# A change to a kernel

A Trainium2 kernel in raw Bass. Each change is traced through the code before it is run; then its result is given, and at the end why.

## The inputs

From the reference program:

~~~python
D_MODEL = 1024
BATCH = 1
SEQ = 512
DEPTH = 1
GRID_W = 64
CTX_LEN = 256
NA_HEADS = 8
NA_HEAD_DIM = 64
NA_WIDTH = NA_HEADS * NA_HEAD_DIM
NA_KH = 8
NA_KW = 16
NA_QB_W = 16
NA_KB_W = NA_QB_W + NA_KW
NA_NCB = GRID_W // NA_QB_W
HG_HEADS = 4
HG_DK = 128
HG_WIDTH = HG_HEADS * HG_DK
HG_CHUNK = 64
MIX_WIDTH = NA_WIDTH + HG_WIDTH
IN_COLS = 3 * NA_WIDTH + 5 * HG_WIDTH
PEER_HEADS = 8
PEER_NKEYS = 128
PEER_EXPERTS = PEER_NKEYS * PEER_NKEYS
PEER_TOPK = 16
PEER_DQ = 256
PEER_BLOCK = 128
N_MOD = 6
EPS = 1e-6
DEPTH_2 = 2
BLOCK = 128
RET_HEADS = 4
RET_DIM = 128
SB_HEADS = 8
SB_DIM = 64
DIFF_HEADS = 8
DIFF_DIM = 64
REL_BUCKETS = 32
REL_MAX_DIST = 128
D_FF = 2816
CONV_W = 3
ALPHA = (2 * DEPTH_2) ** 0.25
BETA = (8 * DEPTH_2) ** -0.25
LN_EPS = 1e-5
ROPE_BASE = 10000.0
RET_W = RET_HEADS * RET_DIM
SB_W = SB_HEADS * SB_DIM
EVEN_IN = 4 * RET_W + 3 * SB_W
EVEN_SPLITS = [RET_W, 2 * RET_W, 3 * RET_W, 4 * RET_W, 4 * RET_W + SB_W, 4 * RET_W + 2 * SB_W]
def setup_inputs(seed=0):
    out = dict(first_inputs(seed))
    for name, value in second_inputs(seed + 1).items():
        if name != "x":
            out[name + "_2"] = value
    return out
def setup_inputs(seed=0):
    import zlib
    import numpy as np
    out = dict(_drawn_inputs(seed))
    spreads = {}
    factors = {'b_mod': 4.555,
     'norm1': 4.495,
     'norm2': 13.128,
     'na_rpb': 8.0,
     'hg_lb': 4.556,
     'hg_norm': 5.717,
     'lam_q1_2': 8.0,
     'lam_k1_2': 8.0,
     'lam_q2_2': 42.44,
     'lam_k2_2': 33.528,
     'subln_g_2': 27.516,
     'conv_b_2': 6.339}
    for name, (base, spread) in spreads.items():
        noise = np.random.default_rng([zlib.crc32(name.encode()), seed]).standard_normal(out[name].shape)
        drawn = base * np.exp(spread * noise) if base else spread * noise
        out[name] = jnp.asarray(drawn.astype(out[name].dtype))
    for name, factor in factors.items():
        out[name] = (out[name] * factor).astype(out[name].dtype)
    return out
~~~

## The kernel

This version passes the check below. Parts that the changes do not touch are left out, as marked.

~~~python
from contextlib import ExitStack
import concourse.bass as bass
import numpy as np
from concourse import mybir
F32 = mybir.dt.float32
F32R = mybir.dt.float32r
U32 = mybir.dt.uint32
U8 = mybir.dt.uint8
ALU = mybir.AluOpType
ACT = mybir.ActivationFunctionType
AX = mybir.AxisListType
P = 128
D = 1024
KT = D // P
S = 512
C = 256
# ... lines 17 to 23 left out
PEER_HEADS, NKEYS, TOPK = 8, 128, 16
SLOTS = PEER_HEADS * TOPK
TT = S // P
RET_HEADS, SB_HEADS, DIFF_HEADS = 4, 8, 8
D_FF = 2816
FT = D_FF // P
# ... lines 30 to 35 left out
BLK = 8
NSLOT = 4
NROW = 8
PARTS = [(0, 0, SLOTS // 2), (0, SLOTS // 2, SLOTS)] + [(j, 0, SLOTS) for j in range(1, TT)]
# ... lines 40 to 47 left out
FIRST, NCHUNK = {}, 0
for _name, _n in SECTIONS:
    FIRST[_name] = NCHUNK
# ... lines 51 to 61 left out
for _name, _tiles in [("h1", KT), ("hc", KT), ("mix1", KT), ("h2", KT), ("x2", KT), ("mix2", KT), ("x3", KT), ("x4", KT),
                      ("mix3", KT), ("x5", KT)]:
# ... lines 64 to 74 left out
def build(nc, t):
    ctx = ExitStack()
    place = {}
    with ctx:
# ... lines 79 to 83 left out
        def over(name, dt, shape=None, column=0):
            offset, whole = place[name]
            return nc.alloc_sbuf_tensor_at(f"{name}_{'r' if dt == F32R else 'f'}{column}", shape or whole, dt,
                                           offset=offset + 4 * column)
        def sem(name):
            return ctx.enter_context(nc.semaphore(name))
        RING = sb("RING", [P, NSLOT, BLK * P])
        RHI = sb("RHI", [P, NSLOT, BLK * P], F32R)
        XL, XC = sb("XL", [P, KT, S]), sb("XC", [P, KT, C])
        HL, HC = sb("HL", [P, KT, S]), sb("HC", [P, KT, C])
        AR = sb("AR", [P, 30720])
        PAR = sb("PAR", [P, NPAR])
        IDN, ONES = sb("IDN", [P, P]), sb("ONES", [P, P])
# ... lines 97 to 100 left out
        STAT = sb("STAT", [P, S])
        SMALL = sb("SMALL", [P, 256])
        RLO, HL_R, HC_R, XC_R = (over(n, F32R) for n in ("RING", "HL", "HC", "XC"))
# ... lines 104 to 106 left out
        def bank(b, a=0, n=512):
            return PS[:, b * 512 + a:b * 512 + a + n]
# ... lines 109 to 115 left out
        chunk_used = sem("chunk_used")
        phase = sem("phase_done")
        dve_step, act_step, pool_step = sem("vector_step"), sem("scalar_step"), sem("gpsimd_step")
        w_high, w_split = sem("chunk_high_parts"), sem("chunk_split")
        x_split = sem("activations_split")
        norm_out = sem("norm_out")
        s_out = sem("output_written")
        def barrier(eng, n):
            eng.drain().then_inc(phase, 1)
            eng.wait_ge(phase, 4 * n)
        def passing(eng, n):
            eng.drain().then_inc(phase, 1)
        class Steps:
            def __init__(self, eng, s):
                self.eng, self.s, self.n = eng, s, 0
            def done(self, ins):
                ins.then_inc(self.s, 1)
                self.n += 1
            def wait(self):
                self.eng.wait_ge(self.s, self.n)
# ... lines 136 to 154 left out
        MIX = ar(23552, 4096).rearrange("p (a b) -> p a b", a=8)
        EW = ar(27648, 3072)
        SQ = ar(0, 6144)
        def parts_at(a, n=KT):
            return over("AR", F32R, [P, n, S], a)
        over_mix = parts_at(23552)
        H1S, HCS, H2S = (over_mix, HL_R), (XC_R, HC_R), (parts_at(8192), parts_at(12288))
        MIXS, X2S, X4S = (parts_at(8192), over_mix), (over_mix, HL_R), (parts_at(16384), parts_at(20480))
        XFS = (parts_at(22528), parts_at(26624))
        FACTS = (parts_at(0, FT), parts_at(FT * S, FT))
# ... lines 165 to 169 left out
        FULL = ar(FT * S, FT * S).rearrange("p (a b) -> p a b", a=FT)
# ... lines 171 to 192 left out
        NEGMAX, ROWSUM, ROWINV = (SMALL[:, 32 * j:32 * j + 32] for j in range(3))
        B = HLF[:, 0:3072]
# ... lines 195 to 213 left out
        GATE, RAW, GA = XCF[:, 512:1024], XCF[:, 1024:1536], XCF[:, 1536:2048]
        ROWS_UV = [ar(4096 + 2 * D * j, 2 * D) for j in range(6)] + [
            RHI_F[:, 2 * j:2 * j + 2, :].rearrange("p a b -> p (a b)") for j in range(2)]
        WEIGHT = HCF[:, 1152:1664]
# ... lines 218 to 222 left out
        COS, SIN = ar(18432, 512), ar(18944, 512)
        DECAY = four(19456)
        PAST, NPAST, NTRI, NONE = (ar(21504 + 128 * j, 128) for j in range(4))
        SDEC = NP_
        RO = EW[:, 0:2048].rearrange("p (a b) -> p a b", a=4)
        RSQ = HLF[:, 0:2048].rearrange("p (a b) -> p a b", a=4)
# ... lines 229 to 240 stand in the diff
        ctx_sq, ctx_sum, ctx_root, ctx_scaled = sem("ctx_sq"), sem("ctx_sum"), sem("ctx_root"), sem("ctx_scaled")
        n1 = {"use": 0, **{k: sem(f"n1_{k}") for k in ("sq", "sum", "root", "scaled")}}
        rms_sems = {k: sem(f"rms_{k}") for k in ("res", "sq", "sum", "root", "scaled")}
        n2, nf = ({"use": j, **rms_sems} for j in range(2))
        ln_sems = {k: sem(f"ln_{k}") for k in ("res", "sq", "sum", "root", "scaled", "mean", "dev")}
        ln = [{"use": j, **ln_sems} for j in range(4)]
        def after(eng, s, key, n, per):
            eng.wait_ge(s[key], s["use"] * per + n)
        v_turned = sem("v_turned")
        proj = [sem(f"proj{j}_evacuated") for j in range(3)]
        na = {k: sem(f"na_{k}") for k in ("bias", "s", "max", "exp", "p", "t", "pt", "av", "o", "inv")}
        lb_ready = sem("lower_bound_ready")
        hg_sems = {k: sem(f"hg_{k}") for k in ("f", "lf", "ready", "qe", "at", "d", "e", "qk", "a", "p", "kd", "kt",
                                               "kz", "u")}
        hg = [{"use": d, **hg_sems} for d in range(2)]
        ho = {k: sem(f"ho_{k}") for k in ("o", "sq", "sum", "root")}
        wq_evac, ht_full, ht_evac = sem("wq_evacuated"), sem("ht_full"), sem("ht_evacuated")
        pk_s, pk_sc, pk_top, pk_exp, pk_idx = (sem(f"pk_{k}") for k in ("s", "sc", "top", "exp", "idx"))
        uv_copied, uv_copied_late = sem("peer_uv_copied"), sem("peer_uv_copied_late")
        row_landed = [sem(f"row_landed{j}") for j in range(NROW)]
        row_used, dotted = sem("rows_used"), sem("rows_dotted")
        gelu, weight_ready, gate_ready = sem("gelu"), sem("weight_ready"), sem("gate_ready")
        diag_ready, po_evac, po_t = sem("diag_ready"), sem("po_evacuated"), sem("po_transposed")
        strip_split = sem("strips_split")
        rt = {k: sem(f"rt_{k}") for k in ("s", "d", "av", "o", "sum", "dev", "sq", "var", "root")}
        sb_const = sem("sb_constants_ready")
# ... lines 267 to 274 stand in the diff
        nc_block = ctx.enter_context(nc.Block())
        @nc_block.sync
        def _(sp):
            sp.dma_start(XL[:], t["xl"]).then_inc(s_in, 16)
            sp.dma_start(PAR[:], t["par"]).then_inc(s_in, 16)
            sp.dma_start(XC[:], t["xc"]).then_inc(s_in, 16)
            sp.dma_start(IDN[:], t["ident"]).then_inc(s_in, 16)
            sp.dma_start(ONES[:], t["ones"]).then_inc(s_in, 16)
            for c in range(FIRST["rq"]):
                if c >= NSLOT:
                    sp.wait_ge(chunk_used, c - NSLOT + 1)
                sp.dma_start(RING[:, c % NSLOT, :], t["wstream"][c]).then_inc(w_landed[c % NSLOT], 16)
                for i in COPIES_AFTER.get(c, ()):
                    copy_rows(sp, i, uv_copied)
            with sp.Fori(FIRST["rq"] // NSLOT, NCHUNK // NSLOT) as g:
# ... lines 290 to 296 stand in the diff
        def _(pool):
            steps = Steps(pool, pool_step)
            pool.dma_start(BT, t["na_bias"]).then_inc(s_bt, 16)
            barrier(pool, 1)
            barrier(pool, 2)
            pool.dma_start(XCF, t["level_masks"]).then_inc(s_hm, 16)
# ... lines 303 to 315 left out
            for d in range(2):
# ... lines 317 to 319 left out
                for y in range(14):
# ... lines 321 to 325 left out
                    lo, hi = slice(0, m), slice(m, 2 * m)
# ... lines 327 to 330 left out
                    pool.tensor_tensor(ev[:, :, ks], ref, bv[:, :, ks], ALU.subtract).then_inc(s["d"], 1)
                after(pool, s, "qk", 14, 14)
                bu, last = B.rearrange("p (u s) -> p u s", u=24), (P - 1 if d == 0 else 0)
                pool.tensor_tensor(EW.rearrange("p (u s) -> p u s", u=24),
                                   bu[:, :, last:last + 1].to_broadcast([P, 24, P]), bu,
                                   ALU.subtract).then_inc(s["d"], 1)
# ... lines 337 to 342 left out
            pool.wait_ge(chunk_used, FIRST["wq"] + 16)
            pool.wait_ge(pk_s, 16)
            for i, (tt, lo, hi) in enumerate(PARTS):
                pool.wait_ge(pk_idx, i + 1)
                for j in range(lo, hi):
# ... lines 348 to 354 left out
            for dst, name in ((COS, "cos"), (SIN, "sin"), (ar(19456, 2048), "decay"), (ar(21504, 512), "sb_masks")):
                pool.dma_start(dst, t[name]).then_inc(s_even, 16)
            barrier(pool, 9)
            pool.wait_ge(proj[1], 8)
            pool.wait_ge(s_even, 64)
            rotary(pool, steps, RK, RKR, HCF)
# ... lines 361 to 367 stand in the diff
            def split(name, k):
                pe.wait_ge(x_split, SPLIT_FROM[name] + k + 1)
            def parts(c, k):
# ... lines 371 to 381 stand in the diff
                        if k == KT - 1:
                            mm.then_inc(chunk_used, 1)
                if together and follow is not None:
                    follow(0)
                for i in range(together, n):
                    pe.wait_ge(w_split, nth_split(c + i) + 1)
                    b = base + i
                    if b >= 3:
                        if isinstance(free, dict):
                            after(pe, free, "res", b - 2, KT)
                        else:
                            pe.wait_ge(free, b - 2)
                    for k in range(KT):
                        mm = three_passes(to(b), parts(c + i, k), tile(xs, k), pe, k == 0, k == KT - 1)
                    if xs2 is not None:
                        for k in range(KT):
                            mm = three_passes(to2(b), parts(c + i, k), tile(xs2, k), pe, k == 0, k == KT - 1)
                    mm.then_inc(chunk_used, 1)
                    if follow is not None and i >= 2:
                        follow(i - 2)
                if follow is not None:
                    follow(n - 2)
# ... lines 404 to 410 stand in the diff
                        for x in range(2):
                            k = 2 * j + x
                            w = [part(ring, c + j, 512 * x, 512) for ring in (RHI, RLO)]
                            mm = three_passes(bank(first + i), tile(xs, k, cols), w, pe, k == 0, k == KT - 1)
                    mm.then_inc(chunk_used, 1)
                return base + len(stationary)
            def token_columns(n):
                return slice(P * n, P * n + P)
            def total(b, src, ready, n=S, piece=None):
                for k in range(KT):
                    if piece is not None:
                        pe.wait_ge(ready, piece * (k + 1))
                    mm = pe.matmul(bank(b, 0, n), ONES[:], src[:, k, :], start=(k == 0), stop=(k == KT - 1))
                return mm
            squares = ar(0, 4096).rearrange("p (k s) -> p k s", k=KT)
            def add_up(b, x, k, s, ready, total):
                after(pe, s, ready, k + 1, KT)
                mm = pe.matmul(bank(b), ONES[:], x[:, k, :], start=(k == 0), stop=(k == KT - 1))
# ... lines 429 to 432 left out
            def mean(s):
                return lambda k: add_up(6, XL, k, s, "res", "mean")
# ... lines 435 to 437 left out
            def modulation(c, which):
                for i in which:
# ... lines 440 to 443 left out
                    mm.then_inc(chunk_used, 1)
            main, side = (lambda i: bank(i % 3)), (lambda i: bank(3 + i % 3, 0, C))
            pe.wait_ge(s_in, 80)
            pe.wait_ge(n1["sq"], 1)
            total(0, SQ[:, 0:4096].rearrange("p (k s) -> p k s", k=KT), None).then_inc(n1["sum"], 1)
# ... lines 449 to 453 left out
            free = proj[0]
# ... lines 455 to 458 left out
                b = tiles(FIRST[name], 4, H1S, "h1", main, free, b, HCS, side)
# ... lines 460 to 469 left out
                b = tiles(FIRST[name], 4, H1S, "h1", main, free, b, HCS, side)
# ... lines 471 to 606 left out
            free = proj[1]
# ... lines 608 to 698 left out
            def ffn(l):
# ... lines 700 to 702 left out
                for k in range(KT):
                    split(("x3", "x5")[l], k)
                    for j in range(3):
                        mm = three_passes(bank(j), parts(c0 + j, k), tile(XFS, k), pe, k == 0, k == KT - 1)
                        if k == KT - 1:
                            mm.then_inc(chunk_used, 1)
# ... lines 709 to 713 left out
                c, follow = FIRST[f"down{l}"], mean(ln[2 * l + 1])
                for k in range(KT):
                    if k >= 3:
                        after(pe, ln[2 * l + 1], "res", k - 2, KT)
                    for f in range(FT):
# ... lines 719 to 723 left out
                        if n % BLK == BLK - 1:
                            mm.then_inc(chunk_used, 1)
                    if n % BLK != BLK - 1:
                        mm.then_inc(u["down"], 1)
                    if k >= 2:
                        follow(k - 2)
                follow(KT - 2)
                follow(KT - 1)
                variance(ln[2 * l + 1])
            def weights_up(pe, u, c0, g, j):
                pe.wait_ge(w_split, g * BLK + (nth_split(c0 + j) + 1))
                pe.wait_ge(u["evac"], g * BLK + (2 * FT * u["use"] + j + 1))
                for k in range(KT):
                    mm = three_passes(bank(j % 4), parts(c0 + j, k), tile(XFS, k), pe, k == 0, k == KT - 1)
                mm.then_inc(chunk_used, 1)
            ffn(0)
            passing(pe, 14)
            free = proj[2]
# ... lines 742 to 748 stand in the diff
            pe.wait_ge(strip_split, DIFF_HEADS)
            n_df = DIFF_HEADS * TT
            def df_scores(i):
                h, ib = divmod(i, TT)
# ... lines 753 to 761 stand in the diff
                mm.then_inc(df["s"], 1)
            def df_turn(i):
                pe.wait_ge(df["w"], i + 1)
                if i >= 2:
                    pe.wait_ge(df["wt"], i - 1)
                for j in range(i % TT + 1):
                    mm = pe.transpose(bank(4 + i % 2, P * j, P), DP[i % 2][0][:, P * j:P * j + P], IDN[:])
                mm.then_inc(df["t"], 1)
            def df_values(i):
                h, ib = divmod(i, TT)
                pe.wait_ge(df["wt"], i + 1)
                if ib == 0 and h >= 2:
                    pe.wait_ge(df["o"], h - 1)
# ... lines 775 to 782 stand in the diff
                    df_scores(i)
                if 2 <= i < n_df + 2:
# ... lines 785 to 801 stand in the diff
            def chunk(c):
                act.wait_ge(chunk_used, c + 1)
            def root(out, src, scale, eps):
                return act.activation(out, src, ACT.Sqrt, scale=scale, bias=par(eps))
            def rms(s, gain, shift, to):
                for k in range(KT):
                    after(act, s, "res", k + 1, KT)
                    act.activation(ar(S * k, S), XL[:, k, :], ACT.Square).then_inc(s["sq"], 1)
                after(act, s, "sum", 1, 1)
                root(STAT[:], bank(6), 1.0 / D, "eps").then_inc(s["root"], 1)
                scale(s, gain, shift, to)
            def scale(s, gain, shift, to):
                for k in range(KT):
                    after(act, s, "scaled", k + 1, KT)
                    act.activation(to[:, k, :], HL[:, k, :], ACT.Identity, scale=gain(k), bias=shift(k)).then_inc(norm_out, 1)
            def layer_norm(s, g, b):
                for k in range(KT):
                    after(act, s, "dev", k + 1, KT)
                    act.activation(ar(S * k, S), HL[:, k, :], ACT.Square).then_inc(s["sq"], 1)
                after(act, s, "sum", 1, 1)
                root(STAT[:], bank(7), 1.0 / D, "ln_eps").then_inc(s["root"], 1)
                scale(s, lambda k: g[:, k:k + 1], lambda k: b[:, k:k + 1], XL)
            act.wait_ge(s_in, 80)
            act.activation(SQ[:, 0:4096], XL[:].rearrange("p k s -> p (k s)"), ACT.Square).then_inc(n1["sq"], 1)
            act.activation(SQ[:, 4096:6144], XCF, ACT.Square).then_inc(ctx_sq, 1)
            act.activation(CS[:], par("cc"), ACT.Silu).then_inc(cs_ready, 1)
            act.wait_ge(n1["sum"], 1)
            root(STAT[:], bank(0), 1.0 / D, "eps").then_inc(n1["root"], 1)
            act.wait_ge(ctx_sum, 1)
            root(SMALL[:], bank(1, 0, C), 1.0 / D, "eps").then_inc(ctx_root, 1)
# ... lines 832 to 838 left out
            free = proj[0]
            b = 0
            def done(ins):
                ins.then_inc(free, 1)
            for i in range(4):
                chunk(FIRST["q"] + i)
                done(act.activation(QT[:, i, :].rearrange("p (b r c) -> p r b c", b=NCB, r=ROWS),
                                    bank(b % 3).rearrange("p (r b c) -> p r b c", r=ROWS, b=NCB), ACT.Copy,
                                    scale=0.125))
# ... lines 848 to 884 left out
            for i in range(n_na + 2):
                if i < n_na:
# ... lines 887 to 889 left out
                    act.activation(NP_[i % 3], bank(i % 3), ACT.Exp, bias=NEGMAX[:, i:i + 1],
                                   accum_out=ROWSUM[:, i:i + 1]).then_inc(na["exp"], 1)
# ... lines 892 to 897 left out
            for d in range(2):
# ... lines 899 to 906 left out
                last = P - 1 if d == 0 else 0
# ... lines 908 to 944 left out
            def top_exp(i):
                lo, hi = PARTS[i][1:]
# ... lines 947 to 949 left out
            for tt in range(TT):
                for j in range(0, SLOTS, 2):
# ... lines 952 to 960 left out
                    for x in range(2):
                        act.activation(WEIGHT[:, n + x:n + x + 1], GA[:, n + x:n + x + 1], ACT.Copy,
                                       scale=GATE[:, n + x:n + x + 1]).then_inc(weight_ready, 1)
                    for x in range(2):
# ... lines 965 to 967 left out
                        act.activation(DIAG[:, (n + x) % NDIAG, :], IDN[:], ACT.Copy,
                                       scale=WEIGHT[:, n + x:n + x + 1]).then_inc(diag_ready, 1)
# ... lines 970 to 975 left out
            free = proj[1]
# ... lines 977 to 1006 left out
            for h in range(SB_HEADS):
# ... lines 1008 to 1013 left out
                steps.wait()
                steps.done(act.activation(x, x, ACT.Exp, scale=-1.0))
                steps.wait()
# ... lines 1017 to 1021 left out
            def ln_params(name, l):
                a = PCOL[name][0] + KT * l
                return PAR[:, a:a + KT]
            def ffn(l):
                u, cw, cb = up[l], PCOL["conv_w"][0] + 3 * 2 * FT * l, PCOL["conv_b"][0] + 2 * FT * l
                c0 = FIRST[f"up{l}"]
                def pair(g, j):
                    for x in (2 * j, 2 * j + 1):
                        act.wait_ge(chunk_used, g * BLK + (c0 + x + 1))
                        if x == 2 * j:
                            act.wait_ge(u["act"], g * 4 + (FT * l + j + 1))
                        act.activation(HL[:, x, :], bank(x % 4), ACT.Identity,
                                       scale=PAR[:, bass.ds(g * BLK + (cw + 2 * 2 * FT + x), 1)],
                                       bias=PAR[:, bass.ds(g * BLK + (cb + x), 1)]).then_inc(u["c"], 1)
                    act.wait_ge(u["evac"], g * BLK + (2 * FT * l + 4 + x + 1))
                    act.activation(HL[:, x, :], HL[:, x, :], ACT.Silu).then_inc(u["sg"], 1)
                with act.Fori(0, 2 * FT // BLK) as g:
                    for j in range(4):
                        pair(g, j)
                for j in range(2 * FT % BLK // 2):
                    pair(2 * FT // BLK, j)
                layer_norm(ln[2 * l + 1], ln_params("ln2_g", l), ln_params("ln2_b", l))
            layer_norm(ln[0], ln_params("ln1_g", 0), ln_params("ln1_b", 0))
            barrier(act, 13)
            ffn(0)
# ... lines 1047 to 1066 stand in the diff
                    if i >= 2:
                        act.wait_ge(df["t"], i - 1)
                    for x in range(2):
# ... lines 1070 to 1093 stand in the diff
            def split_chunk(c, g=0, per=0):
                hi, lo, x = (r[:, c % NSLOT, :] for r in (RHI, RLO, RING))
                n = nth_split(c)
                dve.wait_ge(w_landed[c % NSLOT], g * (16 * per // NSLOT) + 16 * (c // NSLOT + 1))
                dve.tensor_copy(hi, x).then_inc(w_high, 1)
                dve.wait_ge(w_high, g * per + (n + 1))
                dve.tensor_tensor(lo, x, hi.bitcast(F32), ALU.subtract).then_inc(w_split, 1)
            ahead = NSLOT - 1
            def first_chunks(name):
                for c in range(ahead):
                    split_chunk(FIRST[name] + c)
            def chunks(name, done=0):
                for c in range(done, dict(SECTIONS)[name]):
                    split_chunk(FIRST[name] + c)
            def split_tile(x, hi, lo, to, n=1):
                steps.done(dve.tensor_copy(hi, x))
                steps.wait()
                dve.tensor_tensor(lo, x, hi.bitcast(F32), ALU.subtract).then_inc(to, n)
# ... lines 1112 to 1114 left out
            def split_mix(*which):
                for k in which or range(KT):
                    split_tile(MIX[:, k, :], MIXS[0][:, k, :], MIXS[1][:, k, :], x_split)
            def finish(s, src, name, x, parts):
                after(dve, s, "root", 1, 1)
                steps.done(dve.reciprocal(STAT[:], STAT[:]))
                steps.wait()
                for k in range(KT + 2):
                    if k < KT:
                        dve.tensor_tensor(HL[:, k, :], src[:, k, :], STAT[:], ALU.mult).then_inc(s["scaled"], 1)
# ... lines 1125 to 1128 left out
            def layer_norm(s, early, name, x, parts):
                after(dve, s, "mean", 1, 1)
                for k in range(KT):
                    dve.scalar_tensor_tensor(HL[:, k, :], bank(6), -1.0 / D, XL[:, k, :], ALU.mult,
                                             ALU.add).then_inc(s["dev"], 1)
                early()
                finish(s, HL, name, x, parts)
# ... lines 1136 to 1142 left out
                dve.tensor_tensor(HL[:, k, :], XL[:, k, :], STAT[:], ALU.mult).then_inc(n1["scaled"], 1)
# ... lines 1144 to 1189 left out
            for d in range(2):
# ... lines 1191 to 1215 left out
                for y in range(14):
                    m, a = 1 << (y // 2), 1024 * (y % 2)
                    view = lambda x: x[:, a:a + 1024].rearrange("p (n m) -> p n m", m=2 * m)
                    lo, hi = slice(0, m), slice(m, 2 * m)
# ... lines 1220 to 1298 left out
            def best_pairs(i, between):
                tt, lo, hi = PARTS[i]
                h0, h1, n = lo // TOPK, hi // TOPK, hi - lo
# ... lines 1302 to 1436 left out
                split_tile(x, SBS[h % 2][0][:], SBS[h % 2][1][:], st["sp"])
# ... lines 1438 to 1450 left out
            def mix_out(name, s, *norm):
                c = FIRST[name]
                residual(s, c, KT, ahead, lambda k: k, lambda k: dve.wait_ge(chunk_used, c + k + 1), *norm)
            def ffn(l, *norm):
                u, cw, c0 = up[l], PCOL["conv_w"][0] + 3 * 2 * FT * l, FIRST[f"up{l}"]
                def pair(g, j):
                    for x in (2 * j, 2 * j + 1):
                        split_chunk(c0 + x + ahead, g, BLK)
                        dve.wait_ge(u["c"], g * BLK + (2 * FT * l + x + 1))
                        dve.scalar_tensor_tensor(HL[:, x, 1:S], bank(x % 4, 0, S - 1),
                                                 PAR[:, bass.ds(g * BLK + (cw + 2 * FT + x), 1)], HL[:, x, 1:S],
                                                 ALU.mult, ALU.add).then_inc(u["half"], 1)
                        dve.wait_ge(u["half"], g * BLK + (2 * FT * l + x + 1))
                        dve.scalar_tensor_tensor(HL[:, x, 2:S], bank(x % 4, 0, S - 2),
                                                 PAR[:, bass.ds(g * BLK + (cw + x), 1)], HL[:, x, 2:S],
                                                 ALU.mult, ALU.add).then_inc(u["evac"], 1)
                    dve.wait_ge(u["sg"], g * 4 + (FT * l + j + 1))
                    hi, lo, x = (f[:, bass.ds(g * 4 + j, 1), :].rearrange("p a s -> p (a s)") for f in FACTS + (FULL,))
                    dve.tensor_tensor(x, HL[:, 2 * j, :], HL[:, 2 * j + 1, :], ALU.mult).then_inc(u["full"], 1)
                    dve.wait_ge(u["full"], g * 4 + (FT * l + j + 1))
                    dve.tensor_copy(hi, x).then_inc(u["high"], 1)
                    dve.wait_ge(u["high"], g * 4 + (FT * l + j + 1))
                    dve.tensor_tensor(lo, x, hi.bitcast(F32), ALU.subtract).then_inc(u["act"], 1)
                with dve.Fori(0, 2 * FT // BLK) as g:
                    for j in range(4):
                        pair(g, j)
                for j in range(2 * FT % BLK // 2):
                    pair(2 * FT // BLK, j)
                def ready(k):
                    last = FT * k + FT - 1
                    if last % BLK == BLK - 1:
                        dve.wait_ge(chunk_used, FIRST[f"down{l}"] + last // BLK + 1)
                    else:
                        tiles = [(FT * n + FT - 1) % BLK != BLK - 1 for n in range(KT)]
                        after(dve, u, "down", sum(tiles[:k + 1]), sum(tiles))
                residual(ln[2 * l + 1], FIRST[f"down{l}"], FT, ahead, lambda k: (FT * k + FT - 1) // BLK, ready, *norm)
            dve.drain().then_inc(up_sems["evac"], 4)
            dve.drain().then_inc(up_sems["act"], 4)
            first_chunks("out_e")
            split_mix()
            mix_out("out_e", ln[0], lambda: first_chunks("up0"), "x3", XL, XFS)
# ... lines 1492 to 1500 stand in the diff
            barrier(dve, 15)
# ... lines 1502 to 1511 stand in the diff
                    for x in range(2):
                        ins = dve.tensor_reduce(DNM[:, 2 * i + x:2 * i + x + 1], bank(2 * (i % 2) + x, 0, n), AX.X, ALU.max,
                                                negate=True)
                    ins.then_inc(df["max"], 1)
                if 1 <= i <= n_df:
                    k = i - 1
                    dve.wait_ge(df["exp"], 2 * k + 2)
                    steps.done(dve.reciprocal(DRI[:, 2 * k:2 * k + 2], DRS[:, 2 * k:2 * k + 2]))
                    steps.wait()
                    steps.done(dve.tensor_tensor(DRI[:, 2 * k + 1:2 * k + 2], DRI[:, 2 * k + 1:2 * k + 2], NLAM, ALU.mult))
                    p0, p1 = (DP[k % 2][x][:, 0:P * (k % TT + 1)] for x in range(2))
# ... lines 1523 to 1546 stand in the diff
    return w.reshape(4, 2, P, 512).transpose(0, 2, 1, 3).reshape(4, P, BLK * P)
def down_chunks(w):
    blocks = w.reshape(FT, P, KT, P).transpose(2, 0, 1, 3).reshape(FT, BLK, P, P)
    return blocks.transpose(0, 2, 1, 3).reshape(FT, P, BLK * P)
def columns(v):
    return np.moveaxis(v.reshape(-1, P), 1, 0)
def constants():
# ... lines 1554 to 1557 left out
    for d in range(2):
        masks[:, d, 0] = np.eye(P)
        for lv in range(1, 8):
            m = 1 << (lv - 1)
            late = i // m % 2 == 1
            s_half, t_half = (~late, late) if d == 0 else (late, ~late)
# ... lines 1564 to 1589 left out
def layout(a):
# ... lines 1591 to 1613 left out
    lam = np.zeros((P, 4), np.float32)
# ... lines 1615 to 1649 left out
~~~

## The check

Each version is built for the chip and then run in the instruction-level simulator with its race detector on. The run must end, and the outputs must be finite and agree with the reference within bounds. A version can fail by a data race, a semaphore race, a deadlock, NaN or inf, wrong values, a read of memory that it has not written, or a refusal by the build. The simulator fills memory that was never written with NaN and refuses most reads of bytes that still belong to an earlier tile. The race detector takes semaphore waits and drains, with what follows from them, as order. Queue order serves between TensorE's matmuls and transposes, except in the row-tile case below; on another engine it does not order a compute instruction's write after an earlier compute instruction's read, whatever the distance. It also counts as data races, when nothing orders them, two engines on one PSUM bank and 32-partition quadrant, reads included; two matmuls from different row tiles of one tiling mode into one bank and quadrant; and two Pool instructions in which different Q7 cores both read or both write the same 16 partitions, the cores being counted from each operand's start partition. A wait on an engine's compute instruction covers its earlier compute instructions. Most reads of SBUF or PSUM bytes last written under another tensor's name are refused, padding included.

## Change 1, to the kernel above

~~~diff
--- before.py
+++ after.py
@@ -229,12 +229,23 @@
         RST = HLF[:, 2048:4096].rearrange("p (a b) -> p a b", a=4)
         SBL, SBP, SBA = [HLF[:, 0:SBW], EW[:, 0:SBW]], [HLF[:, SBW:2 * SBW], EW[:, SBW:2 * SBW]], HLF[:, 2 * SBW:3 * SBW]
         eight = lambda a: ar(a, 4096).rearrange("p (a b) -> p a b", a=8)
-        DQ, DK, STRIP, DSQ = eight(0), eight(4096), eight(12288), eight(16384)
+        DQL, DKL = over("AR", F32R, [P, KT, S], 0), over("AR", F32R, [P, KT, S], 4096)
+        DK, STRIP = eight(4096), eight(12288)
+        DQH = over("AR", F32R, [P, KT, S], 24576)
+        DKH = [over("AR", F32R, [P, S], 28672 + S * h)[:] for h in range(4)] + [
+            over("HL", F32R, [P, S], 3072 + S * h)[:] for h in range(2)] + [
+            over("AR", F32R, [P, S], 16384 + S * h)[:] for h in (6, 7)]
+        DLATE = 6
+        MIX3S = parts_at(16384), parts_at(20480)
+        DO = eight(20480)
         DV = ar(8192, 4096).rearrange("p (a b) -> p a b", a=TT)
         DP = [[HLF[:, 1024 * j + 512 * r:1024 * j + 512 * r + 512] for r in range(2)] for j in range(2)]
         DWT = [HLF[:, 2048 + 512 * j:2560 + 512 * j] for j in range(2)]
         DNM, DRS, DRI = SMALL[:, 0:64], SMALL[:, 64:128], SMALL[:, 128:192]
         LAMS, NLAM, SUBG = SMALL[:, 192:198], SMALL[:, 198:199], SMALL[:, 199:200]
+        DSS = DROOT = SMALL[:, 200:232]
+        DJUNK = [STAT[:, P * j:P * j + P] for j in range(TT)]
+        DHALF = 6
         s_bt, s_hm, masks_ready = sem("bias_table_landed"), sem("level_masks_landed"), sem("level_masks_ready")
         s_keys, s_even, s_strip = sem("keys_landed"), sem("even_tables_landed"), sem("strips_landed")
         cs_ready, mod_ready = sem("silu_c_ready"), sem("modulation_ready")
@@ -267,8 +278,9 @@
         st = {k: sem(f"sb_{k}") for k in ("z", "l", "read", "sp", "w", "a", "o", "ev")}
         up_sems = {k: sem(f"up_{k}") for k in ("c", "half", "evac", "sg", "full", "high", "act", "down")}
         up = [{"use": l, **up_sems} for l in range(2)]
-        df = {k: sem(f"df_{k}") for k in ("lam", "lams", "lame", "s", "max", "exp", "w", "t", "wt", "av", "o", "sq",
-                                          "sum", "root")}
+        df = {k: sem(f"df_{k}") for k in ("lam", "lams", "lame", "late", "s", "max", "exp", "w", "t", "wt", "av", "o",
+                                          "squares", "root", "scaled", "scaled_last", "turned")}
+        dv_evac = sem("dv_evacuated")
         def copy_rows(eng, i, done):
             rows, x = slice(COPY_ROWS * (i // 2), COPY_ROWS * (i // 2 + 1)), i % 2
             eng.dma_start(PEER_UV[rows, D * x:D * x + D], t[("peer_u", "peer_v")[x]][rows]).then_inc(done, 16)
@@ -290,7 +302,7 @@
                 for j in range(NSLOT):
                     sp.wait_ge(chunk_used, g * NSLOT + (j - NSLOT + 1))
                     sp.dma_start(RING[:, j, :], t["wstream"][g * NSLOT + j]).then_inc(w_landed[j], 16)
-            sp.wait_ge(phase, 4 * 19)
+            sp.wait_ge(phase, 4 * 17)
             sp.dma_start(t["out"], XL[:]).then_inc(s_out, 16)
             sp.wait_ge(s_out, 16)
         @nc_block.gpsimd
@@ -361,7 +373,14 @@
             for n in range(10, 15):
                 barrier(pool, n)
             pool.dma_start(STRIP, t["strips"]).then_inc(s_strip, 16)
-            for n in range(15, 20):
+            barrier(pool, 15)
+            pool.wait_ge(df["root"], 2)
+            for h in range(DHALF):
+                for ib in range(TT):
+                    o = DO[:, h, P * ib:P * ib + P]
+                    ins = pool.tensor_scalar(o, o, DROOT[:, TT * h + ib:TT * h + ib + 1], None, ALU.mult)
+                ins.then_inc(df["scaled"], 1)
+            for n in range(16, 18):
                 barrier(pool, n)
         @nc_block.tensor
         def _(pe):
@@ -371,11 +390,13 @@
                 return part(RHI, c, P * k, P), part(RLO, c, P * k, P)
             def tile(xs, k, cols=slice(None)):
                 return [x[:, k, cols] for x in xs]
-            def tiles(c, n, xs, name, to, free, base=0, xs2=None, to2=None, follow=None):
+            def tiles(c, n, xs, name, to, free, base=0, xs2=None, to2=None, follow=None, lead=None):
                 together = 3 if base == 0 else 0
                 if together:
                     pe.wait_ge(w_split, nth_split(c + together - 1) + 1)
                 for k in range(KT if together else 0):
+                    if lead is not None:
+                        lead(k)
                     split(name, k)
                     for i in range(together):
                         mm = three_passes(to(i), parts(c + i, k), tile(xs, k), pe, k == 0, k == KT - 1)
@@ -404,7 +425,8 @@
                     follow(n - 1)
                 return base + n
             def token_tiles(c, stationary, first, free, base):
-                pe.wait_ge(free, base)
+                if free is not None:
+                    pe.wait_ge(free, base)
                 for j in range(4):
                     pe.wait_ge(w_split, nth_split(c + j) + 1)
                     for i, (xs, cols) in enumerate(stationary):
@@ -742,7 +764,8 @@
             b = tiles(FIRST["dq"], 8, X4S, "x4", main, free)
             b = tiles(FIRST["dk"], 8, X4S, "x4", main, free, b)
             for x in range(2):
-                b = token_tiles(FIRST["dv"] + 4 * x, [(X4S, token_columns(n)) for n in range(TT)], 4 - 4 * x, free, b)
+                token_tiles(FIRST["dv"] + 4 * x, [(X4S, token_columns(n)) for n in range(TT)], 4 - 4 * x,
+                            None if x else free, b)
             barrier(pe, 15)
             pe.wait_ge(df["lam"], 1)
             pe.matmul(bank(7, 0, 2), ONES[:], LAMS[:, 0:2], start=True, stop=True).then_inc(df["lams"], 1)
@@ -753,9 +776,14 @@
                 n = P * (ib + 1)
                 if i >= 2:
                     pe.wait_ge(df["exp"], 2 * i - 2)
+                if ib == 0 and h >= DLATE:
+                    pe.wait_ge(df["late"], h - DLATE + 1)
                 for x in range(2):
-                    r = slice(64 * x, 64 * x + 64)
-                    pe.matmul(bank(2 * (i % 2) + x, 0, n), DQ[r, h, P * ib:P * ib + P], DK[r, h, 0:n], start=True, stop=False)
+                    r, q = slice(64 * x, 64 * x + 64), slice(P * ib, P * ib + P)
+                    b = bank(2 * (i % 2) + x, 0, n)
+                    pe.matmul(b, DQH[r, h, q], DKH[h][r, 0:n], start=True, stop=False)
+                    pe.matmul(b, DQH[r, h, q], DKL[r, h, 0:n], start=False, stop=False)
+                    pe.matmul(b, DQL[r, h, q], DKH[h][r, 0:n], start=False, stop=False)
                     for m, y in enumerate(STRIPS):
                         mm = pe.matmul(bank(2 * (i % 2) + x, 0, n), IDN_R[:], y[h // 4][:, h % 4, S - n:S], start=False,
                                        stop=(m == 1))
@@ -775,8 +803,8 @@
                 if i == TT:
                     pe.wait_ge(df["lame"], 1)
                 for j in range(ib + 1):
-                    mm = pe.matmul(bank(6 + h % 2, P * ib, P), DV[:, j, P * h:P * h + P],
-                                   DWT[i % 2][:, P * j:P * j + P], start=(j == 0), stop=(j == ib))
+                    mm = pe.matmul(bank(6 + h % 2, P * ib, P), DWT[i % 2][:, P * j:P * j + P],
+                                   DV[:, j, P * h:P * h + P], start=(j == 0), stop=(j == ib))
                 mm.then_inc(df["av"], 1)
             for i in range(n_df + 3):
                 if i < n_df:
@@ -785,17 +813,25 @@
                     df_turn(i - 2)
                 if i >= 3:
                     df_values(i - 3)
-            barrier(pe, 16)
-            for h in range(DIFF_HEADS):
-                pe.wait_ge(df["sq"], h + 1)
-                pe.matmul(bank(h), ONES[:], DSQ[:, h, :], start=True, stop=True).then_inc(df["sum"], 1)
-            passing(pe, 17)
-            pe.wait_ge(df["root"], 3)
-            tiles(FIRST["out_o"], KT, MIXS, "mix3", main, ln[2], follow=mean(ln[2]))
+            def turn_head(h):
+                if h >= DIFF_HEADS:
+                    return
+                if h < DHALF:
+                    pe.wait_ge(df["scaled"], h + 1)
+                else:
+                    pe.wait_ge(df["scaled_last"], h - DHALF + 1)
+                if h >= 3:
+                    split("mix3", h - 3)
+                for ib in range(TT):
+                    mm = pe.transpose(bank(3 + h % 3, P * ib, P), DO[:, h, P * ib:P * ib + P], IDN[:])
+                mm.then_inc(df["turned"], 1)
+            for h in range(2):
+                turn_head(h)
+            tiles(FIRST["out_o"], KT, MIX3S, "mix3", main, ln[2], follow=mean(ln[2]), lead=lambda k: turn_head(k + 2))
             variance(ln[2])
-            passing(pe, 18)
+            passing(pe, 16)
             ffn(1)
-            barrier(pe, 19)
+            barrier(pe, 17)
         @nc_block.scalar
         def _(act):
             steps = Steps(act, act_step)
@@ -1047,20 +1083,18 @@
             barrier(act, 14)
             free = proj[2]
             b = 0
-            for name, dst, by in (("dq", DQ, 0.125), ("dk", DK, 1.0)):
-                for i in range(8):
-                    chunk(FIRST[name] + i)
-                    act.activation(dst[:, i, :], bank(b % 3), ACT.Copy, scale=by).then_inc(free, 1)
-                    b += 1
             for x in range(2):
                 chunk(FIRST["dv"] + 4 * x + 3)
                 for i in range(TT):
-                    act.activation(DV[:, i, 512 * x:512 * x + 512], bank(4 - 4 * x + i), ACT.Copy).then_inc(free, 1)
+                    act.activation(DV[:, i, 512 * x:512 * x + 512], bank(4 - 4 * x + i), ACT.Copy).then_inc(dv_evac, 1)
             barrier(act, 15)
             act.wait_ge(df["lams"], 1)
             act.activation(LAMS[:, 2:4], bank(7, 0, 2), ACT.Exp).then_inc(df["lame"], 1)
             n_df = DIFF_HEADS * TT
-            for i in range(n_df + 1):
+            def head_root(h0, h1):
+                act.wait_ge(df["squares"], h1)
+                root(DROOT[:, TT * h0:TT * h1], DSS[:, TT * h0:TT * h1], 1.0 / P, "ln_eps").then_inc(df["root"], 1)
+            for i in range(n_df + 4):
                 if i < n_df:
                     n = P * (i % TT + 1)
                     act.wait_ge(df["max"], i + 1)
@@ -1070,24 +1104,24 @@
                         act.activation(DP[i % 2][x][:, 0:n], bank(2 * (i % 2) + x, 0, n), ACT.Exp,
                                        bias=DNM[:, 2 * i + x:2 * i + x + 1],
                                        accum_out=DRS[:, 2 * i + x:2 * i + x + 1]).then_inc(df["exp"], 1)
-                if i >= 1:
+                if i == TT * DHALF + 6:
+                    head_root(0, DHALF)
+                if 1 <= i <= n_df:
                     k = i - 1
                     n = P * (k % TT + 1)
                     act.wait_ge(df["t"], k + 1)
                     if k >= 2:
                         act.wait_ge(df["av"], k - 1)
                     act.activation(DWT[k % 2][:, 0:n], bank(4 + k % 2, 0, n), ACT.Copy).then_inc(df["wt"], 1)
+                if i >= 7 and (i - 7) % TT == 0:
+                    h = (i - 7) // TT
+                    act.wait_ge(df["av"], TT * (h + 1))
+                    act.activation(DO[:, h, :], bank(6 + h % 2), ACT.Copy).then_inc(df["o"], 1)
+            head_root(DHALF, DIFF_HEADS)
+            layer_norm(ln[2], ln_params("ln1_g", 1), ln_params("ln1_b", 1))
             barrier(act, 16)
-            for h in range(DIFF_HEADS):
-                act.activation(DSQ[:, h, :], MIX[:, h, :], ACT.Square).then_inc(df["sq"], 1)
-            for h in range(DIFF_HEADS):
-                act.wait_ge(df["sum"], h + 1)
-                root(HL[:, h, :], bank(h), 1.0 / P, "ln_eps").then_inc(df["root"], 1)
+            ffn(1)
             barrier(act, 17)
-            layer_norm(ln[2], ln_params("ln1_g", 1), ln_params("ln1_b", 1))
-            barrier(act, 18)
-            ffn(1)
-            barrier(act, 19)
         @nc_block.vector
         def _(dve):
             steps = Steps(dve, dve_step)
@@ -1492,9 +1526,19 @@
             barrier(dve, 13)
             ffn(0, lambda: first_chunks("dq"), "x4", XL, X4S)
             barrier(dve, 14)
-            chunks("dq", ahead)
-            for name in ("dk", "dv"):
-                chunks(name)
+            for c in range(16):
+                split_chunk(FIRST["dq"] + c + ahead)
+                dve.wait_ge(chunk_used, FIRST["dq"] + c + 1)
+                h, by = c % 8, (1.0 if c >= 8 else 0.125)
+                if c >= 8 + DLATE:
+                    dve.tensor_copy(DK[:, h, :], bank(c % 3)).then_inc(proj[2], 1)
+                else:
+                    hi, lo = (DKH[h], DKL[:, h, :]) if c >= 8 else (DQH[:, h, :], DQL[:, h, :])
+                    steps.done(dve.tensor_scalar(hi, bank(c % 3), by, None, ALU.mult))
+                    steps.wait()
+                    dve.scalar_tensor_tensor(lo, bank(c % 3), by, hi.bitcast(F32), ALU.mult, ALU.subtract
+                                             ).then_inc(proj[2], 1)
+            chunks("dv", ahead)
             dve.wait_ge(s_strip, 16)
             for h in range(DIFF_HEADS):
                 split_tile(STRIP[:, h, :], STRIPS[0][h // 4][:, h % 4, :], STRIPS[1][h // 4][:, h % 4, :], strip_split)
@@ -1502,10 +1546,12 @@
             lam = par("lam").rearrange("p (n x) -> p n x", x=2)
             dve.tensor_tensor(LAMS[:, 0:2].unsqueeze(2), lam[:, :, 0:1], lam[:, :, 1:2], ALU.mult).then_inc(df["lam"], 1)
             dve.tensor_scalar(SUBG, par("sub_g"), 1.0 - LAM_INIT, None, ALU.mult)
+            for h in range(DLATE, DIFF_HEADS):
+                split_tile(DK[:, h, :], DKH[h], DKL[:, h, :], df["late"])
             dve.wait_ge(df["lame"], 1)
             steps.done(dve.scalar_tensor_tensor(NLAM, LAMS[:, 3:4], -LAM_INIT, LAMS[:, 2:3], ALU.add, ALU.subtract))
             n_df = DIFF_HEADS * TT
-            for i in range(n_df + 3):
+            for i in range(n_df + 5):
                 if i < n_df:
                     n = P * (i % TT + 1)
                     dve.wait_ge(df["s"], i + 1)
@@ -1523,24 +1569,41 @@
                     steps.done(dve.tensor_scalar(p0, p0, DRI[:, 2 * k:2 * k + 1], None, ALU.mult))
                     steps.wait()
                     dve.scalar_tensor_tensor(p0, p1, DRI[:, 2 * k + 1:2 * k + 2], p0, ALU.mult, ALU.add).then_inc(df["w"], 1)
-                if i >= 3 and (i - 3) % TT == TT - 1:
-                    h = (i - 3) // TT
-                    dve.wait_ge(df["av"], i - 2)
-                    dve.tensor_copy(MIX[:, h, :], bank(6 + h % 2)).then_inc(df["o"], 1)
+                if i >= 8 and (i - 8) % TT == 0:
+                    h = (i - 8) // TT
+                    dve.wait_ge(df["o"], h + 1)
+                    if h:
+                        dve.wait_ge(df["squares"], h)
+                    for ib in range(TT):
+                        o = DO[:, h, P * ib:P * ib + P]
+                        ins = dve.scalar_tensor_tensor(DJUNK[ib], o, 1.0, o, ALU.mult, ALU.mult,
+                                                       accum_out=DSS[:, TT * h + ib:TT * h + ib + 1])
+                    ins.then_inc(df["squares"], 1)
+                if i == TT * DHALF + 7:
+                    dve.wait_ge(df["root"], 1)
+                    dve.reciprocal(DROOT[:, 0:TT * DHALF], DROOT[:, 0:TT * DHALF]).then_inc(df["root"], 1)
+                if n_df - ahead <= i < n_df:
+                    split_chunk(FIRST["out_o"] + i - (n_df - ahead))
+            dve.wait_ge(df["root"], 3)
+            last = DROOT[:, TT * DHALF:TT * DIFF_HEADS]
+            steps.done(dve.reciprocal(last, last))
+            steps.wait()
+            for h in range(DHALF, DIFF_HEADS):
+                for ib in range(TT):
+                    o = DO[:, h, P * ib:P * ib + P]
+                    ins = dve.tensor_scalar(o, o, DROOT[:, TT * h + ib:TT * h + ib + 1], None, ALU.mult)
+                ins.then_inc(df["scaled_last"], 1)
+            for h in range(DIFF_HEADS):
+                hi, lo = (x[:, h, :] for x in MIX3S)
+                dve.wait_ge(df["turned"], h + 1)
+                steps.done(dve.tensor_scalar(hi, bank(3 + h % 3), SUBG, None, ALU.mult))
+                steps.wait()
+                dve.scalar_tensor_tensor(lo, bank(3 + h % 3), SUBG, hi.bitcast(F32), ALU.mult, ALU.subtract
+                                         ).then_inc(x_split, 1)
+            mix_out("out_o", ln[2], lambda: first_chunks("up1"), "x5", XL, XFS)
             barrier(dve, 16)
-            first_chunks("out_o")
-            for h in range(DIFF_HEADS):
-                dve.wait_ge(df["root"], h + 1)
-                steps.done(dve.reciprocal(HL[:, h, :], HL[:, h, :]))
-                steps.wait()
-                steps.done(dve.scalar_tensor_tensor(MIX[:, h, :], MIX[:, h, :], SUBG, HL[:, h, :], ALU.mult, ALU.mult))
-                steps.wait()
-                split_mix(h)
+            ffn(1, lambda: None, None, None, None)
             barrier(dve, 17)
-            mix_out("out_o", ln[2], lambda: first_chunks("up1"), "x5", XL, XFS)
-            barrier(dve, 18)
-            ffn(1, lambda: None, None, None, None)
-            barrier(dve, 19)
 def feature_chunks(w):
     return w.reshape(KT, P, -1, P).transpose(2, 1, 0, 3).reshape(-1, P, BLK * P)
 def token_chunks(w):
~~~

### Trace

1. The diff, hunk by hunk.
- Layout: DQL at AR 0, DKL at 4096, DQH at 24576, DKH[0..3] at 28672, DKH[4..5] at HL 3072, DKH[6..7] at AR 19456; MIX3S at 16384 and 20480; DO at 20480; DSS=DROOT at SMALL 200:232; DJUNK on STAT.
- Semaphores: `late`, `squares`, `scaled`, `scaled_last`, `turned`, `dv_evac` come; `sq`, `sum` go.
- SP: the final phase is 4*17. Pool: scales heads 0..5, then barriers 16 and 17.
- PE: `lead` hook, `free=None`, three-pass scores, swapped operands in `df_values`, `turn_head`, renumbered phases.
- ACT: no dq/dk evacuation; DO copies, `head_root`, loop to 36 trips.
- DVE: evacuates dq/dk, late split, squares, reciprocals, scaling, split to MIX3S, out_o chunks inside the loop.

2. Memory. Is any placement live twice? AR holds DQL 0..4095, DKL 4096..8191, DV 8192..12287, STRIP 12288..16383, X4S 16384..24575, DQH 24576..28671, DKH[0..3] 28672..30719. HL holds DP 0..2047, DWT 2048..3071, DKH[4..5] 3072..4095. These are disjoint before barrier 15. DKH[6..7] lie inside X4S high tiles, and their `split_tile(DK[:, h, :], DKH[h], DKL[:, h, :], df["late"])` comes after DVE's barrier 15, when PE has drained its dv matmuls. DO also lies in X4S and is first written after ACT's barrier 15. The definition of STRIPS is left out, so its placement cannot be compared.

3. Names. DK[6..7] are written by `dve.tensor_copy(DK[:, h, :], ...)` under AR and read by `split_tile` under AR; its low part then replaces those bytes under DKL's name, which PE reads. DO is written and read under AR; MIX3S low is written and read under its own F32R name. `hi.bitcast(F32)` stays on the high tensor. No read crosses names.

4. dq/dk projection. `first_chunks("dq")` covers chunks 0..2. The loop splits c+3, so 3..18; `chunks("dv", ahead)` does 19..23, and 24 chunks are covered. Trip c=0 splits chunk 3, waits for chunk_used +1, reads bank 0 and increments proj[2]. PE tile b=3 waits free 1 before rewriting bank 0. At b=8, free 6 covers bank 2, last used by tile 5. At c=15 the increment is the 16th, and PE's dv waits 16. Each DVE instruction has one PSUM operand, which is legal.

5. dv. x=0 uses banks 4..7 after free 16; x=1 uses banks 0..3 with no wait. Could DVE still read banks 0..2? Free 16 was awaited just before on the same PE queue, so all sixteen evacuations are complete. ACT reads after `chunk`, and ACT's barrier 15 drain stands before scores. Nobody waits on `dv_evac`, and nobody needs to.

6. Scores. Each x writes bank 2*(i%2)+x: three 64-row matmuls, then the strip matmuls, with `start=True` once and the stop on the strip. x=0 and x=1 differ in bank, so the two row tiles do not share one. For h=6, ib=0, PE waits `late` 1; for h=7, `late` 2. DVE issues both before it waits for lame, and PE's `lams` matmul waits only for `lam`, issued earlier. No cycle.

7. Values. `DWT.T @ DV` now gives tokens on partitions and head features along free columns, at P*ib. DO[:, h, P*ib...] is therefore a token row set, and the sum along free is the norm over 128 features. The transpose restores features on partitions, where SUBG is one value per partition. The arithmetic agrees with the removed form, with 1/P and ln_eps kept.

8. The o handshake. ACT copies head h at i=4h+7 after av 4(h+1). PE issues `df_values(4h+3)` on its trip 4h+6, which needs wt 4h+4, from ACT trip 4h+4. Head 0: ACT trip 7; head 7: trip 35, the last of range(36). PE reuses bank 6 for h=2 on trip 11 after o 1. ACT trip 7 needs t 7 from PE trip 8, which needs exp 14, from ACT trip 6. No loop.

9. Squares. DVE runs head h at i=8+4h: 8, 12, ..., 36, the last of range(37). It waits o h+1, and from h=1 `squares` h, so DJUNK rewrites are ordered. DSS columns 4h+ib end at 231, inside SMALL's 256. Each accumulator output has its own column.

10. First root. ACT trip 30 waits squares 6, from DVE trip 28, which needs o 6 from ACT trip 27. DVE trip 31 waits root 1; its exp 62 comes from ACT trip 30 ahead of the root. Root 2 then releases Pool. Could the third increment arrive before the second? `head_root(DHALF, ...)` waits squares 8, issued by DVE after its reciprocal, and a wait covers earlier DVE instructions. So root 2 and root 3 are unambiguous.

11. Pool. It reads DROOT 0..23 and scales DO heads 0..5 in place, SBUF only, start partition 0. DVE's reads of those heads precede root 2. ACT may be writing heads 6 and 7, which are other bytes, as are DSS 24..31.

12. Last heads. DVE waits root 3, inverts with `steps.wait()`, and scales heads 6 and 7. Its own earlier reads of them are ordered through squares, ACT and root 3.

13. `turn_head`. Banks are 3, 4, 5. Is bank 3 free at h=0? ACT's exp for i=31 reads it; PE's `df_values(31)` waited wt 32, which covers that exp, and w 32 covers DVE. Wt 32 also covers banks 4 and 5. Heads 0 and 1 go first, then `lead(k)` turns k+2. Head 3 waits mix3 part 0, and DVE gives that after turned 1. Head 7 waits part 4; k=6 calls head 8, which returns. DVE raises scaled_last before it waits for turned, so head 6 cannot block it.

14. MIX3S low[h] is the very bytes of DO[h]; DVE writes them after `dve.wait_ge(df["turned"], h + 1)`, when all four transposes are done. High 6 and 7 overwrite DKH[6..7], whose score reads precede those transposes.

15. Chunks. Trips 29, 30, 31 split out_o 0..2; the stream slots are free since dv's chunks are used. `mix_out` then continues at `ahead`. PE's first out_o wait asks for the third split, already issued.

16. Tail. DVE's XFS writes from 22528 follow the mean, hence all out_o matmuls on MIX3S low. ACT's square scratch at AR 0 and STAT follow `dev`. Phases: PE passes 16 and reaches 17 only after ffn(1), which needs DVE past 16. Pool, ACT and DVE count 15, 16, 17; SP waits 68. The totals agree. up evac needs 48 for bank 3: 4 drained plus 44.

17. Weighing. No printed line shows an unordered access, a wait without an increment or an illegal operand. The riskiest access is the low MIX3S write over DO, closed by `dve.wait_ge(df["turned"], h + 1)`. The remaining doubt is STRIPS, whose lines are unseen. The forecast is a pass.

Verdict before the run: it passes the check (chance of passing: 82 in 100).

### Result

The version passed the check. It also gave the right result on a Trainium2 chip.

## Why change 1 passed

A near version failed with a data race:

~~~text
RaceCondition: Single-core race (core 0)
WRITE(STAT) without proper synchronization with prior op WRITE(STAT) which is DVE instruction #2530, but this WRITE is only synchronized with DVE instructions through #2529.
Prior Instruction I-21924 : DVE TensorScalarPtr wait:S[df_o]>=7 out=[dt.float32@STAT_set:[[512, 128], [1, 128]], dt.float32@SMALL_set+224:[[256, 128], [1, 1]]] in=[dt.float32@AR_set+23552:[[30720, 128], [1, 128]], 1, dt.float32@AR_set+23552:[[30720, 128], [1, 128]]] op0=AluOpType.mult reverse0=False op1=AluOpType.mult reverse1=False apply_transpose=False is_tensor_scalar_addr=False is_scalar_tensor_tensor=True is_tensor_tensor_scan=False negate_second_output=False 
[cut]
~~~

From that version to this one:

~~~diff
--- before.py
+++ after.py
@@ -1573,4 +1573,6 @@
                     h = (i - 8) // TT
                     dve.wait_ge(df["o"], h + 1)
+                    if h:
+                        dve.wait_ge(df["squares"], h)
                     for ib in range(TT):
                         o = DO[:, h, P * ib:P * ib + P]
~~~

The easiest place to break is the scratch `DJUNK`, four STAT slices that every head's square pass rewrites. Head h writes `DJUNK[ib]` and head h+1 writes the same four slices on the same engine. Under the check, queue order on the Vector engine does not order these writes, so each new head needs a wait on the earlier head's instructions. The lines `if h:` and `dve.wait_ge(df["squares"], h)` give it: `squares` reaches h when the last of head h-1's four instructions completes, and a wait on an engine's compute instruction covers its earlier compute instructions.

The near version lacks exactly these two lines. Its message names a WRITE(STAT) after a prior WRITE(STAT), synchronized only through DVE #2529 while the prior write is #2530. The prior instruction waits `df_o` >= 7, writes STAT at column 0 and its accumulator at SMALL+224, and reads AR+23552: `DSS` column 200 + 4*6 and `DO` at 20480 + 512*6, so head 6, ib 0. The later write is cut off in the message; likely it is head 7's first one, into the same `DJUNK[0]`. For heads 1 to 6 a `steps.wait()` in a trip between already covers the earlier head's writes; trips 33 to 36 have none, so there the added wait decides. The check states the rule for a write after an earlier read; the message shows it for a write after a write.

The trace in hindsight. The forecast was right. Step 9 decided it: "from h=1 `squares` h, so DJUNK rewrites are ordered", which is the very line that the near version lacks. Recounted: heads run at trips 8 to 36, `DSS` ends at column 231, the `up` evac wait of `ffn(1)` for bank 3 at j = 3 needs 48 = 4 + 44, and SP's 68 is 4*17. Step 2 left STRIPS open because its lines are left out; the pass settles that doubt for the simulator, and the right result on the chip agrees. Step 16's account of STAT and XFS rested partly on left-out residual lines, and the run found no race there.

To carry over. When a loop on the Vector engine reuses a throwaway output, such as the main output beside an `accum_out`, check that each new pass waits on a semaphore raised by the previous pass's last write to it or by a later compute instruction of that engine, directly or through another engine that waited for it before its own increment, or that a drain stands between.
